# Macaron SwiGLU block with chunked sink attention and RMS norms

A Trainium2 kernel in raw Bass, and a series of changes to it. Each change is traced through the code, then its result is given.

The kernel runs a half-step SwiGLU block, chunked grouped-query attention with sinks, a second half-step SwiGLU block and a final RMS norm on `x_res`, which stays in SBUF. Most matmuls use operands split into a high and a low part: ScalarE writes the high part, VectorE subtracts to get the low part, and TensorE adds three passes in PSUM. Each norm squares on ScalarE and forms the reciprocal root on VectorE and ScalarE. GpSimd weighs into one of four `hn` slots, which is then scaled; VectorE's `finish` does both for the last norm's last two tiles. Except in the last norm, TensorE transposes the slot into a PSUM bank pair. The down, QKV and output-projection products go through a ring of four PSUM banks counted by `ring_full` and `ring_free`. Several buffers share SBUF regions, and every order between engines, and between dependent VectorE steps, is made by a counted semaphore.

## The kernel

This version passes the check below. Parts that the changes do not touch are left out, as marked.

~~~python
from contextlib import ExitStack
import concourse.bass as bass
from concourse import mybir
P = 128
T, D, F = 1024, 1024, 2816
TT, KD = T // P, D // P
HALF = 512
GROUP = 2 * P
GROUPS = F // GROUP
HEADS, KV_HEADS, DH, CHUNK = 16, 4, 64, 64
KV_DIM = KV_HEADS * DH
EPS = 1e-6
RING = 4
TURN_LAG = 3
F32, F32R = mybir.dt.float32, mybir.dt.float32r
ALU, ACT, AX = mybir.AluOpType, mybir.ActivationFunctionType, mybir.AxisListType
DOWN_UNITS = 2 * TT
QKV_UNITS = 4 + 10
O_UNITS = 32
R_FFN1 = 0
R_QKV = R_FFN1 + GROUPS * DOWN_UNITS
R_O = R_QKV + 2 * QKV_UNITS
R_FFN2 = R_O + 2 * O_UNITS
S_FFN1 = 0
S_QKV = S_FFN1 + 6 * GROUPS
S_O = S_QKV + 24
# ... lines 27 to 29 left out
QKV_TILES = [("v", 0, 0), ("v", 1, 0)] + [t for i in range(2)
                                          for t in [("k", i, 0)] + [("q", i, e) for e in range(4)]]
QKV_SLOT = [1, 3, 5]
Q_SLOT = {(0, 0): 4, (0, 1): 0, (1, 0): 2, (1, 1): 4}
SPLIT_AHEAD = [[16], [17], [18], [19, 20], [21], [22], [23], []]
# ... lines 35 to 38 left out
def turn_bank(m):
    return 4 + 2 * (m % 2) if m < N_FFN1 + TT else 2
# ... lines 41 to 43 left out
def trunk(nc, x, ffn1_norm, ffn1_w_gate, ffn1_w_up, ffn1_w_down, mix_norm, ffn2_norm,
# ... lines 45 to 53 left out
    def sb(name, region, shape, dt=F32, skip=0):
        return nc.alloc_sbuf_tensor_at(name, shape, dt, offset=place[region] + skip)
# ... lines 56 to 68 left out
    norm_w = sb("norm_w", "norm_w", [P, D])
    q_T = {key: sb(f"q_T{key[0]}{key[1]}", "w", [P, HALF // CHUNK, 4, CHUNK], skip=slot * 8192)
           for key, slot in Q_SLOT.items()}
    k_T = sb("k_T", "stage_u", [P, 2, T])
    v_at = sb("v_at", "act", [P, 2 * TT, KV_DIM])
    probs = sb("probs", "hn", [P, 4, 4, P])
    probs_T_hi = sb("probs_T_hi", "tmp", [P, 2, 4 * P], F32R, skip=4096)
    v_split = sb("v_split", "hn", [P, 2, 2, P], F32R, skip=2 * 4096)
    probs_T_lo = sb("probs_T_lo", "hn", [P, 2, 4 * P], F32R, skip=3 * 4096)
    b_o_row = sb("b_o_row", "tmp", [P, D], skip=4096)
    ident = sb("ident", "rest", [P, P])
    v_bias = sb("v_bias", "rest", [P, KV_DIM], skip=512)
    stat = sb("stat", "rest", [P, 6, 4], skip=1536)
    SS, VAR, RVAR, R0, CORR, RSTD = range(6)
    soft = sb("soft", "rest", [P, 5, 4, 4], skip=1536 + 96)
    TOP, NEG_MAX, SINK_ARG, SINK_EXP, SUM = range(5)
# ... lines 85 to 92 left out
    with ctx:
        def sem(name):
            return ctx.enter_context(nc.semaphore(name))
        def bank(name):
            return ctx.enter_context(nc.psum_tensor(name, [P, HALF], F32))
# ... lines 98 to 119 left out
        square_done = sem("square_done")
        var_done = sem("var_done")
        root_done = sem("root_done")
        rstd_done = sem("rstd_done")
        weighted = sem("weighted")
        hn_done = sem("hn_done")
        turned = sem("turned")
        hT_hi_done = sem("hT_hi_done")
        hT_ready = sem("hT_ready")
        dve_step = sem("dve_step")
        b_o_added = sem("b_o_added")
        v_shifted = sem("v_shifted")
        v_zeroed = sem("v_zeroed")
        scores_done = sem("scores_done")
        max_done = sem("max_done")
        exp_done = sem("exp_done")
        probs_zeroed = sem("probs_zeroed")
        inv_done = sem("inv_done")
        probs_ready = sem("probs_ready")
        probs_turned = sem("probs_turned")
        probs_T_hi_done = sem("probs_T_hi_done")
        probs_T_ready = sem("probs_T_ready")
        v_hi_done = sem("v_hi_done")
        v_split_done = sem("v_split_done")
        pv_done = sem("pv_done")
        o_hi_done = sem("o_hi_done")
        o_ready = sem("o_ready")
        wq_view = w_qkv[:, 0:HEADS * DH].rearrange("(k p) (i s e c) -> i s e p k c", p=P, i=2, s=2, e=4)
        wk_view = w_qkv[:, HEADS * DH:HEADS * DH + KV_DIM].rearrange("(k p) (i c) -> i p k c", p=P, i=2)
        wv_view = w_qkv[:, HEADS * DH + KV_DIM:].rearrange("(k p) (i c) -> i p k c", p=P, i=2)
# ... lines 150 to 152 left out
        def _(sp):
            def row_of(vector):
                return vector.rearrange("(o n) -> o n", o=1).broadcast_to([P, D])
            def load_norm(vector, norms_before):
                if norms_before:
                    sp.wait_ge(weighted, norms_before)
                sp.dma_start(norm_w[:, :], row_of(vector)).then_inc(norm_w_loaded, 16)
            def load_gate_up(gate, up, column):
                sp.dma_start(stage_g[:, :, :], gate[:, bass.ds(column, GROUP)].rearrange("(k p) c -> p k c", p=P)
# ... lines 162 to 221 left out
            for m in range(2):
                load_wo(m)
            sp.wait_ge(a_ready, U_FFN2)
            sp.dma_start(b_o_row[:, :], row_of(b_o)).then_inc(b_o_loaded, 16)
            for n in range(2, 24):
                load_qkv(n)
            load_norm(ffn2_norm, N_FFN2)
            for m in range(2, 16):
                load_wo(m)
            sp.wait_ge(scores_done, 32)
            load_gate_up(ffn2_w_gate, ffn2_w_up, 0)
            sp.wait_ge(split_done, S_FFN2)
            load_down(ffn2_w_down, 0)
            load_groups(ffn2_w_gate, ffn2_w_up, ffn2_w_down, S_FFN2)
            load_norm(final_norm, N_FINAL)
            for t in range(TT):
                sp.wait_ge(hn_done, N_FINAL + t + 1)
                sp.dma_start(out[t * P:(t + 1) * P, :], hn[:, t % 4, :]).then_inc(stored[t % 4], 16)
            for s in range(4):
                sp.wait_ge(stored[s], 16 * TT // 4)
        @block.gpsimd
        def _(pool):
            pool.memset(ident[:, :], 0.0).then_inc(ident_ready, 1)
            pool.wait_ge(ident_ready, 1)
            pool.affine_select(out=ident[:, :], in_=ident[:, :], compare_op=ALU.not_equal, fill=1.0,
                               base=0, pattern=[[-1, P]], channel_multiplier=1).then_inc(ident_ready, 1)
            def weigh(m):
                t = m % TT
                pool.wait_ge(norm_w_loaded, 16 * (m // TT + 1))
                if 4 <= m < N_FINAL + 4:
                    pool.wait_ge(turned, m - 3)
                pool.tensor_tensor(hn[:, m % 4, :], x_res[:, t, :], norm_w[:, :], ALU.mult).then_inc(weighted, 1)
            for t in range(TT):
                pool.wait_ge(x_loaded[t], 16)
                weigh(N_FFN1 + t)
            for t in range(TT):
                pool.wait_ge(ring_free, RING + R_QKV - 2 * (TT - 1 - t))
                weigh(N_MIX + t)
            pool.wait_ge(b_o_loaded, 16)
            for t in range(TT):
                pool.wait_ge(square_done, N_MIX + t + 1)
                pool.tensor_tensor(x_res[:, t, :], x_res[:, t, :], b_o_row[:, :], ALU.add).then_inc(b_o_added, 1)
            pool.wait_ge(ring_full, R_QKV)
            pool.memset(v_at[0:64, 0, :], 0.0).then_inc(v_zeroed, 1)
            for b in range(32):
                pool.wait_ge(inv_done, b + 1)
                if b in (0, 1, 8, 9):
                    pool.memset(probs[:, b % 4, 0:2, 0:CHUNK], 0.0).then_inc(probs_zeroed, 1)
                    pool.wait_ge(probs_zeroed, b + 1 if b < 8 else b - 5)
                pool.tensor_tensor(probs[:, b % 4], probs[:, b % 4],
                                   soft_inv[:, b % 4, :].rearrange("p (j o) -> p j o", o=1).broadcast_to([P, 4, P]),
                                   ALU.mult).then_inc(probs_ready, 1)
            pool.wait_ge(probs_turned, 32)
            for t in range(4):
                pool.wait_ge(ring_free, RING + R_O + O_UNITS)
                if t == 2:
                    pool.wait_ge(pv_done, 32)
                weigh(N_FFN2 + t)
            for t in range(4, TT):
                pool.wait_ge(ring_free, RING + R_FFN2 - 2 * (TT - 1 - t))
                weigh(N_FFN2 + t)
            for t in range(TT - 2):
                pool.wait_ge(ring_free, RING + R_FFN2 + GROUPS * DOWN_UNITS - 2 * (TT - 1 - t))
                if t >= 4:
                    pool.wait_ge(stored[t % 4], 16)
                weigh(N_FINAL + t)
        @block.tensor
        def _(pe):
            def three_passes(psum, parts, first, last):
                mm = None
                for n, ((w_hi, w_lo), (m_hi, m_lo)) in enumerate(parts):
                    for v, (lhs, rhs) in enumerate(((w_hi, m_hi), (w_hi, m_lo), (w_lo, m_hi))):
                        mm = pe.matmul(psum, lhs, rhs, start=(first and n == 0 and v == 0),
                                       stop=(last and n == len(parts) - 1 and v == 2))
                return mm
            def columns(slot, half, ks):
                return [((w_k[:, slot, 0, k, :], w_k[:, slot, 1, k, :]),
                         (hT[:, 0, k, half * HALF:(half + 1) * HALF], hT[:, 1, k, half * HALF:(half + 1) * HALF]))
                        for k in ks]
# ... lines 301 to 303 left out
            def turn(m):
                if m in (N_FFN1, N_MIX):
                    pe.wait_ge(ident_ready, 2) if m == N_FFN1 else pe.wait_ge(gate_up_free, 2 + U_FFN2)
                if m == N_FFN2:
                    pe.wait_ge(o_ready, 32)
                if m > N_FFN1 + TT:
                    pe.wait_ge(hT_ready, m)
                elif m >= 2:
                    pe.wait_ge(hT_ready, m - 1)
                pe.wait_ge(hn_done, m + 1)
                for k in range(KD):
                    mm = pe.transpose(banks[turn_bank(m) + k // 4][:, (k % 4) * P:(k % 4 + 1) * P],
                                      hn[:, m % 4, k * P:(k + 1) * P], ident[:, :])
                mm.then_inc(turned, 1)
            def first_gate_up(u0, s0, m0, turns):
                pe.wait_ge(hT_ready, m0 + 4)
                pe.wait_ge(gate_up_free, u0 + 1)
                for n in range(KD):
                    side, k = divmod(2 * n, KD)
                    if n in turns:
                        turn(m0 + turns[n])
                    if k == 0:
                        pe.wait_ge(split_done, s0 + 1 + side)
                    mm = three_passes(banks[side][:, :], columns(2 * side, 0, (k, k + 1)), k == 0, k + 2 == KD)
                mm.then_inc(gate_up_done, 1)
# ... lines 329 to 333 left out
            def down_unit(r0, u0, s0, i, t, dh):
                d = 2 * t + dh
                if d == 0:
                    pe.wait_ge(split_done, i * 6 + (s0 + 6))
                if dh == 0 and t % 4 == 0:
                    pe.wait_ge(a_ready, i * 4 + (u0 + 3 + t // 4))
                pe.wait_ge(ring_free, i * DOWN_UNITS + (r0 + d + 1))
                three_passes(banks[4 + (r0 + d) % RING][:, :],
                             [((a_T[:, 0, f, t * P:(t + 1) * P], a_T[:, 1, f, t * P:(t + 1) * P]),
                               (w[:, 4 + f, 0, dh * HALF:(dh + 1) * HALF], w[:, 4 + f, 1, dh * HALF:(dh + 1) * HALF]))
                              for f in range(2)], True, True).then_inc(ring_full, 1)
            def swiglu(r0, u0, s0, m_next):
                with pe.Fori(0, GROUPS - 1) as i:
                    gate_up_unit(u0, s0, i, 0, 1)
                    gate_up_unit(u0, s0, i, 1, 0)
                    gate_up_unit(u0, s0, i, 1, 1)
                    for t in range(TT):
                        for dh in range(2):
                            down_unit(r0, u0, s0, i, t, dh)
                    gate_up_unit(u0, s0, i, 0, 0, next_group=1)
                i = GROUPS - 1
                gate_up_unit(u0, s0, i, 0, 1)
                gate_up_unit(u0, s0, i, 1, 0)
                gate_up_unit(u0, s0, i, 1, 1)
                for t in range(TT):
                    for dh in range(2):
                        down_unit(r0, u0, s0, i, t, dh)
                    if m_next is not None and t >= TURN_LAG:
                        turn(m_next + t - TURN_LAG)
            for t in range(4):
                turn(N_FFN1 + t)
            first_gate_up(U_FFN1, S_FFN1, N_FFN1, {1: 4, 3: 5, 5: 6, 6: 7})
            pe.wait_ge(hT_ready, N_FFN1 + TT)
            swiglu(R_FFN1, U_FFN1, S_FFN1, N_MIX)
            def v_unit(half, j):
                r = R_QKV + half * QKV_UNITS + j
                if j == 0:
                    pe.wait_ge(hT_ready, N_MIX + 4 * half + 4)
                    pe.wait_ge(split_done, S_QKV + 12 * half + 2)
                pe.wait_ge(ring_free, r + 1)
                t = 4 * half + j
                slots = slice(QKV_SLOT[0], QKV_SLOT[1] + 1, QKV_SLOT[1] - QKV_SLOT[0])
                three_passes(banks[4 + r % RING][:, 0:KV_DIM],
                             [((hT[:, 0, k, t * P:(t + 1) * P], hT[:, 1, k, t * P:(t + 1) * P]),
                               (w_k[:, slots, 0, k, :], w_k[:, slots, 1, k, :]))
                              for k in range(KD)], True, True).then_inc(ring_full, 1)
            def qk_unit(half, j, part=None):
                r = R_QKV + half * QKV_UNITS + j + 2
                if part != 1:
# ... lines 383 to 403 left out
            def scores(u):
# ... lines 405 to 408 left out
                for s in range(2):
                    rows = slice(64 * s, 64 * s + 64)
                    for cc in range(2):
                        c = 2 * (4 * half + j) + cc
                        for pair in range(2):
# ... lines 414 to 419 left out
                            else:
                                mm = pe.matmul(banks[s][:, col:col + P], lhs,
                                               k_T[rows, i, 64 * (c - 1):64 * (c + 1)], start=True, stop=True)
                    mm.then_inc(scores_done, 1)
            def turn_probs(u):
                for s in range(2):
# ... lines 426 to 429 left out
                    else:
                        pe.wait_ge(hT_ready, N_MIX + TT)
                    for block_ in range(4):
                        mm = pe.transpose(banks[2 + s][:, block_ * P:(block_ + 1) * P], probs[:, b % 4, block_, :], ident[:, :])
                    mm.then_inc(probs_turned, 1)
            def times_v(u):
                pe.wait_ge(v_split_done, u + 1)
                for s in range(2):
                    pe.wait_ge(probs_T_ready, 2 * u + s + 1)
                    for cc in range(2):
                        cols = slice(cc * 256, (cc + 1) * 256)
                        mm = three_passes(banks[2 + s][:, cols],
                                          [((v_split[:, 0, cc, :], v_split[:, 1, cc, :]),
                                            (probs_T_hi[:, s, cols], probs_T_lo[:, s, cols]))], True, True)
                    mm.then_inc(pv_done, 1)
            for j in range(4):
                v_unit(0, j)
                if j < TURN_LAG:
                    turn(N_MIX + TT - TURN_LAG + j)
            for j in range(2, 12):
                qk_unit(0, j)
            pe.wait_ge(hT_ready, N_MIX + TT)
            for j in range(4):
                v_unit(1, j)
# ... lines 454 to 490 left out
        def _(act):
            def hi_of(stage, slot_view):
                act.activation(slot_view, stage, ACT.Copy).then_inc(hi_done, 1)
            def hi_gate_up(f):
                hi_of(stage_g[:, :, f * P:(f + 1) * P], w_k[:, f, 0])
                hi_of(stage_u[:, :, f * P:(f + 1) * P], w_k[:, 2 + f, 0])
            def hi_down():
                for f in range(2):
                    hi_of(stage_d[:, f, :], w[:, 4 + f, 0, :])
            def square(m):
                if m >= 4:
                    act.wait_ge(rstd_done, m - 3)
                if m >= 1:
                    act.wait_ge(square_done, m)
                act.activation(junk[:, :], x_res[:, m % TT, :], ACT.Square,
                               accum_out=stat[:, SS, m % 4:m % 4 + 1]).then_inc(square_done, 1)
            def root(m, tiles=1):
                act.wait_ge(var_done, m + tiles)
                act.activation(stat[:, R0, m % 4:m % 4 + tiles], stat[:, RVAR, m % 4:m % 4 + tiles],
                               ACT.Sqrt).then_inc(root_done, tiles)
            def scale(m):
                act.wait_ge(rstd_done, m + 1)
                act.wait_ge(weighted, m + 1)
                act.activation(hn[:, m % 4, :], hn[:, m % 4, :], ACT.Copy,
                               scale=stat[:, RSTD, m % 4:m % 4 + 1]).then_inc(hn_done, 1)
            def norm_back(m):
                t = m % TT
                act.wait_ge(turned, m + 1)
                for q in range(2):
                    act.activation(hT[:, 0, 4 * q:4 * q + 4, t * P:(t + 1) * P],
                                   banks[turn_bank(m) + q][:, :].rearrange("p (k c) -> p k c", k=4), ACT.Copy
                                   ).then_inc(hT_hi_done, 1)
            def hidden(u0, i, f, half):
                n = i * 4 + (u0 + 2 * f + half)
                act.wait_ge(gate_up_done, n + 1)
                act.wait_ge(gate_up_free, n + 1)
                act.activation(silu_g[:, half, :], banks[2 * half][:, :], ACT.Silu).then_inc(silu_done, 1)
                act.wait_ge(gate_up_free, n + 3)
                act.activation(a_T[:, 0, f, half * HALF:(half + 1) * HALF], a_full[:, half, :], ACT.Copy
                               ).then_inc(a_hi_done, 1)
            def swiglu(r0, u0, l0):
                with act.Fori(0, GROUPS - 1) as i:
                    hidden(u0, i, 0, 0)
                    hidden(u0, i, 0, 1)
                    act.wait_ge(gate_up_loaded, i * 32 + 32 * (l0 + 2))
                    hi_gate_up(0)
                    hidden(u0, i, 1, 0)
                    hidden(u0, i, 1, 1)
                    hi_gate_up(1)
                    act.wait_ge(down_loaded, i * 16 + 16 * (l0 + 2))
                    act.wait_ge(ring_full, i * DOWN_UNITS + (r0 + DOWN_UNITS))
                    hi_down()
                for f in range(2):
                    for half in range(2):
                        hidden(u0, GROUPS - 1, f, half)
            act.wait_ge(ring_free, RING)
            act.activation(stat[:, R0, 0:1], stat[:, RSTD, 0:1], ACT.Sqrt)
            for t in range(TT):
                act.wait_ge(x_loaded[t], 16)
                square(N_FFN1 + t)
                if t in (2, 3, 6, 7):
                    norm_back(N_FFN1 + t - 2)
                root(N_FFN1 + t)
                if t == 3:
                    act.wait_ge(first_loaded, 32)
                    hi_of(stage_g[:, :, 0:P], w_k[:, 0, 0])
                    norm_back(N_FFN1 + 2)
                    norm_back(N_FFN1 + 3)
                    hi_of(stage_u[:, :, 0:P], w_k[:, 2, 0])
            norm_back(N_FFN1 + TT - 2)
            act.wait_ge(gate_up_loaded, 32)
            hi_of(stage_g[:, :, P:2 * P], w_k[:, 1, 0])
            norm_back(N_FFN1 + TT - 1)
            hi_of(stage_u[:, :, P:2 * P], w_k[:, 3, 0])
            act.wait_ge(down_loaded, 16)
            hi_down()
            swiglu(R_FFN1, U_FFN1, 0)
            loads = [0, 0]
            def hi_qkv(n):
                loads[n % 2] += 32 if QKV_TILES[n % 12][0] == "q" else 16
                act.wait_ge(qkv_loaded[n % 2], loads[n % 2])
                if n < 3:
                    act.wait_ge(ring_full, R_QKV) if n == 2 else act.wait_ge(gate_up_done, U_FFN2)
                else:
                    act.wait_ge(ring_full, qkv_done(n - 3))
                hi_of(stage_qkv[:, n % 2], w_k[:, QKV_SLOT[n % 3], 0])
            for n in range(2):
# ... lines 578 to 621 left out
            def take_probs(u):
                for s in range(2):
                    b = 2 * u + s
                    act.wait_ge(probs_turned, b + 1)
                    if b >= 2:
                        act.wait_ge(pv_done, b - 1)
                    else:
                        act.wait_ge(b_o_added, TT)
                    act.activation(probs_T_hi[:, s, :], banks[2 + s][:, :], ACT.Copy).then_inc(probs_T_hi_done, 1)
            def v_hi(u):
                half, i, j = u // 8, u % 8 // 4, u % 4
                t = 4 * half + j
                act.wait_ge(v_shifted, 2 * t + 1)
                if u == 0:
                    act.wait_ge(v_zeroed, 1)
                    act.wait_ge(turned, N_MIX + TT)
                else:
                    act.wait_ge(pv_done, 2 * u)
                act.activation(v_split[:, 0, :, :], v_at[:, 2 * t:2 * t + 2, i * P:(i + 1) * P], ACT.Copy
                               ).then_inc(v_hi_done, 1)
            def take_outputs(u):
                half, i, j = u // 8, u % 8 // 4, u % 4
                t = 4 * half + j
                for s in range(2):
                    b = 2 * u + s
                    rows = slice(64 * s, 64 * s + 64)
                    act.wait_ge(pv_done, b + 1)
                    act.activation(
                        hT[rows, 0, 4 * i:4 * i + 4, t * P:(t + 1) * P].rearrange("p e (c q) -> p e c q", c=2),
                        banks[2 + s][rows, :].rearrange("p (c e q) -> p e c q", c=2, e=4), ACT.Copy
                    ).then_inc(o_hi_done, 1)
            def hi_wo(m):
                g = m // 2
                act.wait_ge(wo_loaded[m % 2], 32 * (m // 2 + 1))
                slot = o_slots(g)[m % 2]
                if g == 0:
                    act.wait_ge(ring_full, qkv_done(21 + m))
                elif g == 1:
                    act.wait_ge(scores_done, 16) if slot == 0 else act.wait_ge(ring_full, qkv_done(23))
                elif slot == 4 and g == 5:
                    act.wait_ge(scores_done, 32)
                else:
                    act.wait_ge(ring_full, R_O + 8 * (g - 1))
                hi_of(stage_d[:, m % 2, :], w[:, slot, 0, :])
            hi_qkv(15)
            for u in range(8):
                if u >= 2:
                    take_outputs(u - 2)
                if u >= 1:
                    v_hi(u - 1)
                exps(u)
                if u >= 1:
                    take_probs(u - 1)
                for n in SPLIT_AHEAD[u]:
                    hi_qkv(n)
                if u == 0:
                    shift_v(1)
                if u == 7:
                    hi_wo(0)
                    hi_wo(1)
            for u in range(8, 16):
                take_outputs(u - 2)
                v_hi(u - 1)
                exps(u)
                take_probs(u - 1)
                hi_wo(u - 6)
            take_outputs(14)
            v_hi(15)
            take_probs(15)
            hi_wo(10)
            hi_wo(11)
            act.wait_ge(ring_free, RING + R_O + O_UNITS)
            for t in range(4):
                square(N_FFN2 + t)
# ... lines 696 to 714 left out
                if t == 7:
                    norm_back(N_FFN2 + 4)
                act.wait_ge(ring_free, RING + R_FFN2 - 2 * (TT - 1 - t))
                square(N_FFN2 + t)
                if t > 4:
                    scale(N_FFN2 + t - 1)
            root(N_FFN2 + TT - 1)
            norm_back(N_FFN2 + 5)
            scale(N_FFN2 + TT - 1)
            norm_back(N_FFN2 + 6)
            norm_back(N_FFN2 + 7)
            act.wait_ge(ring_full, R_O + 8 * 7)
            hi_gate_up(1)
            act.wait_ge(down_loaded, 16 * (GROUPS + 1))
            act.wait_ge(ring_full, R_FFN2)
            hi_down()
            swiglu(R_FFN2, U_FFN2, GROUPS)
            for t in range(TT):
                if t >= 1:
                    root(N_FINAL + t - 1)
                act.wait_ge(ring_free, RING + R_FFN2 + GROUPS * DOWN_UNITS - 2 * (TT - 1 - t))
                square(N_FINAL + t)
                if 1 <= t < TT - 1:
                    scale(N_FINAL + t - 1)
            root(N_FINAL + TT - 1)
        @block.vector
        def _(dve):
            steps = [0]
            def step(ins):
                steps[0] += 1
                ins.then_inc(dve_step, 1)
                dve.wait_ge(dve_step, steps[0])
            def lo_of(n, stage, hi, lo):
                dve.wait_ge(hi_done, n + 1)
                dve.tensor_tensor(lo, stage, hi.bitcast(F32), ALU.subtract).then_inc(split_done, 1)
            def lo_gate_up(n, f):
                lo_of(n, stage_g[:, :, f * P:(f + 1) * P], w_k[:, f, 0], w_k[:, f, 1])
                lo_of(n + 1, stage_u[:, :, f * P:(f + 1) * P], w_k[:, 2 + f, 0], w_k[:, 2 + f, 1])
            def lo_down(n):
                for f in range(2):
                    lo_of(n + f, stage_d[:, f, :], w[:, 4 + f, 0, :], w[:, 4 + f, 1, :])
            def variance(m, tiles=1):
                c = slice(m % 4, m % 4 + tiles)
                dve.wait_ge(square_done, m + tiles)
                step(dve.tensor_scalar(stat[:, VAR, c], stat[:, SS, c], 1.0 / D, EPS, ALU.mult, ALU.add))
                dve.reciprocal(stat[:, RVAR, c], stat[:, VAR, c]).then_inc(var_done, tiles)
            def rstd(m, tiles=1):
                c = slice(m % 4, m % 4 + tiles)
                dve.wait_ge(root_done, m + tiles)
                if tiles == 1:
                    step(dve.scalar_tensor_tensor(out=stat[:, CORR, c], in0=stat[:, R0, c], scalar=stat[:, R0, c],
                                                  in1=stat[:, VAR, c], op0=ALU.mult, op1=ALU.mult))
                else:
                    step(dve.tensor_tensor(stat[:, CORR, c], stat[:, R0, c], stat[:, R0, c], ALU.mult))
                    step(dve.tensor_tensor(stat[:, CORR, c], stat[:, CORR, c], stat[:, VAR, c], ALU.mult))
                step(dve.tensor_scalar(stat[:, CORR, c], stat[:, CORR, c], -0.5, 1.5, ALU.mult, ALU.add))
                dve.tensor_tensor(stat[:, RSTD, c], stat[:, R0, c], stat[:, CORR, c], ALU.mult).then_inc(rstd_done, tiles)
            def scale(m):
                dve.wait_ge(rstd_done, m + 1)
                dve.wait_ge(weighted, m + 1)
                dve.tensor_scalar(hn[:, m % 4, :], hn[:, m % 4, :], stat[:, RSTD, m % 4:m % 4 + 1], None,
                                  ALU.mult).then_inc(hn_done, 1)
            def finish(m):
                t = m % TT
                dve.wait_ge(rstd_done, m + 1)
                dve.wait_ge(norm_w_loaded, 16 * (m // TT + 1))
                if t >= 4:
                    dve.wait_ge(stored[m % 4], 16 * (t // 4))
                dve.scalar_tensor_tensor(out=hn[:, m % 4, :], in0=x_res[:, t, :], scalar=stat[:, RSTD, m % 4:m % 4 + 1],
                                         in1=norm_w[:, :], op0=ALU.mult, op1=ALU.mult).then_inc(hn_done, 1)
            def norm_back(m):
                t = m % TT
                for q in range(2):
                    dve.wait_ge(hT_hi_done, 2 * m + q + 1)
                    ins = dve.tensor_tensor(hT[:, 1, 4 * q:4 * q + 4, t * P:(t + 1) * P],
                                            banks[turn_bank(m) + q][:, :].rearrange("p (k c) -> p k c", k=4),
                                            hT[:, 0, 4 * q:4 * q + 4, t * P:(t + 1) * P].bitcast(F32), ALU.subtract)
                ins.then_inc(hT_ready, 1)
            def hidden(u0, i, f, half):
                n = i * 4 + (u0 + 2 * f + half)
                dve.wait_ge(silu_done, n + 1)
                dve.tensor_tensor(a_full[:, half, :], silu_g[:, half, :], banks[2 * half + 1][:, :], ALU.mult
                                  ).then_inc(gate_up_free, 1)
                dve.wait_ge(a_hi_done, n + 1)
                cols = slice(half * HALF, (half + 1) * HALF)
                dve.tensor_tensor(a_T[:, 1, f, cols], a_full[:, half, :], a_T[:, 0, f, cols].bitcast(F32),
                                  ALU.subtract).then_inc(a_ready, 1)
            def add_to_x(r, bank_, t, dh, factor):
                dve.wait_ge(ring_full, r + 1)
                cols = x_res[:, t, dh * HALF:(dh + 1) * HALF]
                dve.scalar_tensor_tensor(out=cols, in0=banks[4 + bank_][:, :], scalar=factor, in1=cols,
                                         op0=ALU.mult, op1=ALU.add).then_inc(ring_free, 1)
            def add_down(r0, i, t):
                for dh in range(2):
                    add_to_x(i * DOWN_UNITS + (r0 + 2 * t + dh), (r0 + 2 * t + dh) % RING, t, dh, 0.5)
            def swiglu(r0, u0, s0):
                with dve.Fori(0, GROUPS - 1) as i:
                    hidden(u0, i, 0, 0)
                    hidden(u0, i, 0, 1)
                    lo_gate_up(i * 6 + (s0 + 6), 0)
                    hidden(u0, i, 1, 0)
                    hidden(u0, i, 1, 1)
                    add_down(r0, i, 0)
                    add_down(r0, i, 1)
                    lo_gate_up(i * 6 + (s0 + 8), 1)
                    for t in range(2, TT):
                        add_down(r0, i, t)
                    lo_down(i * 6 + (s0 + 10))
                for f in range(2):
                    for half in range(2):
                        hidden(u0, GROUPS - 1, f, half)
            dve.memset(stat[:, RSTD, 0:1], 1.0).then_inc(ring_free, RING)
            dve.memset(stat[:, RSTD, 1:2], 1.0).then_inc(gate_up_free, 2)
            for t in range(TT):
                variance(N_FFN1 + t)
                if t in (2, 3, 6, 7):
                    norm_back(N_FFN1 + t - 2)
                rstd(N_FFN1 + t)
                scale(N_FFN1 + t)
                if t == 3:
                    lo_of(S_FFN1, stage_g[:, :, 0:P], w_k[:, 0, 0], w_k[:, 0, 1])
                    norm_back(N_FFN1 + 2)
                    norm_back(N_FFN1 + 3)
                    lo_of(S_FFN1 + 1, stage_u[:, :, 0:P], w_k[:, 2, 0], w_k[:, 2, 1])
            norm_back(N_FFN1 + TT - 2)
            lo_of(S_FFN1 + 2, stage_g[:, :, P:2 * P], w_k[:, 1, 0], w_k[:, 1, 1])
            norm_back(N_FFN1 + TT - 1)
            lo_of(S_FFN1 + 3, stage_u[:, :, P:2 * P], w_k[:, 3, 0], w_k[:, 3, 1])
            lo_down(S_FFN1 + 4)
            dve.wait_ge(bias_loaded, 8 * 16)
            for cc in range(2):
                dve.tensor_scalar(neg_sink[:, :, :, 2 * cc:2 * cc + 2], sink_raw[:, :, :, :], -1.0, None, ALU.mult
                                  ).then_inc(sink_ready, 1)
            swiglu(R_FFN1, U_FFN1, S_FFN1)
            def lo_qkv(n):
                lo_of(S_QKV + n, stage_qkv[:, n % 2], w_k[:, QKV_SLOT[n % 3], 0], w_k[:, QKV_SLOT[n % 3], 1])
            def take_v(half, j):
                r = R_QKV + half * QKV_UNITS + j
                dve.wait_ge(ring_full, r + 1)
                dve.tensor_tensor(v_at[:, 2 * (4 * half + j) + 1, :], banks[4 + r % RING][:, 0:KV_DIM],
                                  v_bias[:, :], ALU.add).then_inc(ring_free, 1)
            def take_qk(half, j):
                r = R_QKV + half * QKV_UNITS + j + 2
                kind, i, e = QKV_TILES[j]
                dve.wait_ge(ring_full, r + 1)
                src = banks[4 + r % RING][:, :]
                if kind == "k":
                    ins = dve.tensor_scalar(k_T[:, i, half * HALF:(half + 1) * HALF], src, k_bias[:, i:i + 1], None,
                                            ALU.add)
                else:
                    ins = dve.tensor_scalar(q_T[half, i][:, :, e, :], src.rearrange("p (c q) -> p c q", q=CHUNK), q_bias[:, i, e:e + 1], DH ** -0.5,
                                            ALU.add, ALU.mult)
                ins.then_inc(ring_free, 1)
            for t in range(TT):
                if t >= 1:
                    variance(N_MIX + t - 1)
                add_down(R_FFN1, GROUPS - 1, t)
                if t == 0:
                    lo_qkv(0)
                    lo_qkv(1)
                if t >= TURN_LAG:
                    norm_back(N_MIX + t - TURN_LAG)
                if t >= 1:
                    rstd(N_MIX + t - 1)
            variance(N_MIX + TT - 1)
            rstd(N_MIX + TT - 1)
            for j in range(4):
                take_v(0, j)
                if j < TURN_LAG:
                    norm_back(N_MIX + TT - TURN_LAG + j)
                if j == 0:
                    lo_qkv(2)
            lo_qkv(3)
            for n in range(2, 12):
                lo_qkv(n + 2)
                take_qk(0, n)
            lo_qkv(14)
            def maxima(u):
                half, i, j = u // 8, u % 8 // 4, u % 4
                for s in range(2):
                    b = 2 * u + s
                    dve.wait_ge(scores_done, b + 1)
                    step(dve.tensor_reduce(soft[:, TOP, b % 4, :], banks[s][:, :].rearrange("p (j k) -> p j k", j=4),
                                           AX.X, ALU.max, negate=True))
                    step(dve.tensor_tensor(soft[:, NEG_MAX, b % 4, :], soft[:, TOP, b % 4, :], neg_sink[:, i, s, :],
                                           ALU.min))
                    dve.tensor_tensor(soft[:, SINK_ARG, b % 4, :], soft[:, NEG_MAX, b % 4, :], neg_sink[:, i, s, :],
                                      ALU.subtract).then_inc(max_done, 1)
            def inverses(u):
                for s in range(2):
                    b = 2 * u + s
                    dve.wait_ge(exp_done, b + 1)
                    step(dve.tensor_tensor(soft[:, SUM, b % 4, :], soft[:, SUM, b % 4, :], soft[:, SINK_EXP, b % 4, :],
                                           ALU.add))
                    dve.reciprocal(soft_inv[:, b % 4, :], soft[:, SUM, b % 4, :]).then_inc(inv_done, 1)
            def v_lo(u):
                half, i, j = u // 8, u % 8 // 4, u % 4
                t = 4 * half + j
                dve.wait_ge(v_hi_done, u + 1)
                dve.tensor_tensor(v_split[:, 1, :, :], v_at[:, 2 * t:2 * t + 2, i * P:(i + 1) * P],
                                  v_split[:, 0, :, :].bitcast(F32), ALU.subtract).then_inc(v_split_done, 1)
            def take_probs(u):
                for s in range(2):
                    dve.wait_ge(probs_T_hi_done, 2 * u + s + 1)
                    dve.tensor_tensor(probs_T_lo[:, s, :], banks[2 + s][:, :], probs_T_hi[:, s, :].bitcast(F32),
                                      ALU.subtract).then_inc(probs_T_ready, 1)
            def take_outputs(u):
                half, i, j = u // 8, u % 8 // 4, u % 4
                t = 4 * half + j
                for s in range(2):
                    b = 2 * u + s
                    rows = slice(64 * s, 64 * s + 64)
                    dve.wait_ge(o_hi_done, b + 1)
                    def heads(v):
                        return hT[rows, v, 4 * i:4 * i + 4, t * P:(t + 1) * P].rearrange("p e (c q) -> p e c q", c=2)
                    dve.tensor_tensor(heads(1), banks[2 + s][rows, :].rearrange("p (c e q) -> p e c q", c=2, e=4),
                                      heads(0).bitcast(F32), ALU.subtract).then_inc(o_ready, 1)
            def lo_wo(m):
                slot = o_slots(m // 2)[m % 2]
                lo_of(S_O + m, stage_d[:, m % 2, :], w[:, slot, 0, :], w[:, slot, 1, :])
            def add_o(half, n):
                r = R_O + half * O_UNITS + n
                add_to_x(r, r % RING, 4 * half + n % 8 // 2, n % 2, 1.0)
            for j in range(4):
                take_v(1, j)
            lo_qkv(15)
            tile = 2
            for u in range(8):
                maxima(u)
                if u >= 2:
                    take_outputs(u - 2)
                if u >= 1:
                    v_lo(u - 1)
                if u % 4 == 0:
                    take_qk(1, tile)
                    tile += 1
                inverses(u)
                if u >= 1:
                    take_probs(u - 1)
                for n in SPLIT_AHEAD[u]:
                    lo_qkv(n)
                take_qk(1, tile)
                tile += 1
                if u == 7:
                    lo_wo(0)
                    lo_wo(1)
            dve.wait_ge(b_o_added, TT)
            for u in range(8, 16):
                maxima(u)
                take_outputs(u - 2)
                v_lo(u - 1)
                n = 4 * (u - 8)
                add_o(0, n)
                add_o(0, n + 1)
                inverses(u)
                take_probs(u - 1)
                lo_wo(u - 6)
                add_o(0, n + 2)
                add_o(0, n + 3)
            take_outputs(14)
            v_lo(15)
            for n in range(4):
                add_o(1, n)
            take_probs(15)
            lo_wo(10)
            lo_wo(11)
            for n in range(4, 8):
                add_o(1, n)
            variance(N_FFN2, 4)
            add_o(1, 8)
            take_outputs(15)
            rstd(N_FFN2, 4)
            for n in range(9, 24):
                add_o(1, n)
                if n in (12, 13):
                    lo_wo(n)
                if n in (16, 19):
                    norm_back(N_FFN2 + (n - 16) // 3)
                if n in (20, 21):
# ... lines 994 to 1014 left out
            for t in range(TT):
                if t >= 1:
                    variance(N_FINAL + t - 1)
                add_down(R_FFN2, GROUPS - 1, t)
                if t >= 1:
                    rstd(N_FINAL + t - 1)
                if t == TT - 1:
                    finish(N_FINAL + t - 1)
            variance(N_FINAL + TT - 1)
            rstd(N_FINAL + TT - 1)
            finish(N_FINAL + TT - 1)
_SHAPES = {
    "x": [T, D], "ffn1_norm": [D], "ffn1_w_gate": [D, F], "ffn1_w_up": [D, F], "ffn1_w_down": [F, D],
    "mix_norm": [D], "ffn2_norm": [D], "ffn2_w_gate": [D, F], "ffn2_w_up": [D, F], "ffn2_w_down": [F, D],
# ... lines 1029 to 1031 left out
def kernel(**inputs):
# ... lines 1033 to 1038 left out
    for name, shape in _SHAPES.items():
        arrays[f"in_{name}"] = np.ascontiguousarray(inputs[name]).reshape(shape)
        args.append(nc.dram_tensor(f"in_{name}", shape, F32, kind="ExternalInput").ap())
    args.append(nc.dram_tensor("out_dram", [T, D], F32, kind="ExternalOutput").ap())
# ... lines 1043 to 1046 left out
~~~

## The check

Each version is built for the chip and then run in the instruction-level simulator with its race detector on. The run must end, and the outputs must be finite and agree with the reference within bounds. A version can fail by a data race (a PSUM bank conflict among them), a semaphore race, a deadlock, NaN or inf, wrong values, a read of memory that it has not written, or a refusal by the build. The simulator fills memory that was never written with NaN and refuses most reads of bytes that still belong to an earlier tile.

## Change 1, to the kernel above

~~~diff
--- before.py
+++ after.py
@@ -72,9 +72,7 @@
     k_T = sb("k_T", "stage_u", [P, 2, T])
     v_at = sb("v_at", "act", [P, 2 * TT, KV_DIM])
     probs = sb("probs", "hn", [P, 4, 4, P])
-    probs_T_hi = sb("probs_T_hi", "tmp", [P, 2, 4 * P], F32R, skip=4096)
-    v_split = sb("v_split", "hn", [P, 2, 2, P], F32R, skip=2 * 4096)
-    probs_T_lo = sb("probs_T_lo", "hn", [P, 2, 4 * P], F32R, skip=3 * 4096)
+    probs_T = sb("probs_T", "tmp", [P, 2, 4 * P], skip=4096)
     b_o_row = sb("b_o_row", "tmp", [P, D], skip=4096)
     ident = sb("ident", "rest", [P, P])
     v_bias = sb("v_bias", "rest", [P, KV_DIM], skip=512)
@@ -137,10 +135,7 @@
         inv_done = sem("inv_done")
         probs_ready = sem("probs_ready")
         probs_turned = sem("probs_turned")
-        probs_T_hi_done = sem("probs_T_hi_done")
         probs_T_ready = sem("probs_T_ready")
-        v_hi_done = sem("v_hi_done")
-        v_split_done = sem("v_split_done")
         pv_done = sem("pv_done")
         o_hi_done = sem("o_hi_done")
         o_ready = sem("o_ready")
@@ -274,8 +269,6 @@
             pool.wait_ge(probs_turned, 32)
             for t in range(4):
                 pool.wait_ge(ring_free, RING + R_O + O_UNITS)
-                if t == 2:
-                    pool.wait_ge(pv_done, 32)
                 weigh(N_FFN2 + t)
             for t in range(4, TT):
                 pool.wait_ge(ring_free, RING + R_FFN2 - 2 * (TT - 1 - t))
@@ -433,14 +426,18 @@
                         mm = pe.transpose(banks[2 + s][:, block_ * P:(block_ + 1) * P], probs[:, b % 4, block_, :], ident[:, :])
                     mm.then_inc(probs_turned, 1)
             def times_v(u):
-                pe.wait_ge(v_split_done, u + 1)
+                half, i, j = u // 8, u % 8 // 4, u % 4
                 for s in range(2):
-                    pe.wait_ge(probs_T_ready, 2 * u + s + 1)
+                    b = 2 * u + s
+                    pe.wait_ge(probs_T_ready, b + 1)
+                    if s == 0:
+                        pe.wait_ge(v_shifted, 2 * (4 * half + j) + 1)
+                        if u == 0:
+                            pe.wait_ge(v_zeroed, 1)
                     for cc in range(2):
-                        cols = slice(cc * 256, (cc + 1) * 256)
-                        mm = three_passes(banks[2 + s][:, cols],
-                                          [((v_split[:, 0, cc, :], v_split[:, 1, cc, :]),
-                                            (probs_T_hi[:, s, cols], probs_T_lo[:, s, cols]))], True, True)
+                        c = 2 * (4 * half + j) + cc
+                        mm = pe.matmul(banks[2 + s][:, cc * 256:(cc + 1) * 256], v_at[:, c, i * P:(i + 1) * P],
+                                       probs_T[:, s, cc * 256:(cc + 1) * 256], start=True, stop=True)
                     mm.then_inc(pv_done, 1)
             for j in range(4):
                 v_unit(0, j)
@@ -627,18 +624,7 @@
                         act.wait_ge(pv_done, b - 1)
                     else:
                         act.wait_ge(b_o_added, TT)
-                    act.activation(probs_T_hi[:, s, :], banks[2 + s][:, :], ACT.Copy).then_inc(probs_T_hi_done, 1)
-            def v_hi(u):
-                half, i, j = u // 8, u % 8 // 4, u % 4
-                t = 4 * half + j
-                act.wait_ge(v_shifted, 2 * t + 1)
-                if u == 0:
-                    act.wait_ge(v_zeroed, 1)
-                    act.wait_ge(turned, N_MIX + TT)
-                else:
-                    act.wait_ge(pv_done, 2 * u)
-                act.activation(v_split[:, 0, :, :], v_at[:, 2 * t:2 * t + 2, i * P:(i + 1) * P], ACT.Copy
-                               ).then_inc(v_hi_done, 1)
+                    act.activation(probs_T[:, s, :], banks[2 + s][:, :], ACT.Copy).then_inc(probs_T_ready, 1)
             def take_outputs(u):
                 half, i, j = u // 8, u % 8 // 4, u % 4
                 t = 4 * half + j
@@ -667,8 +653,6 @@
             for u in range(8):
                 if u >= 2:
                     take_outputs(u - 2)
-                if u >= 1:
-                    v_hi(u - 1)
                 exps(u)
                 if u >= 1:
                     take_probs(u - 1)
@@ -681,12 +665,10 @@
                     hi_wo(1)
             for u in range(8, 16):
                 take_outputs(u - 2)
-                v_hi(u - 1)
                 exps(u)
                 take_probs(u - 1)
                 hi_wo(u - 6)
             take_outputs(14)
-            v_hi(15)
             take_probs(15)
             hi_wo(10)
             hi_wo(11)
@@ -907,17 +889,6 @@
                     step(dve.tensor_tensor(soft[:, SUM, b % 4, :], soft[:, SUM, b % 4, :], soft[:, SINK_EXP, b % 4, :],
                                            ALU.add))
                     dve.reciprocal(soft_inv[:, b % 4, :], soft[:, SUM, b % 4, :]).then_inc(inv_done, 1)
-            def v_lo(u):
-                half, i, j = u // 8, u % 8 // 4, u % 4
-                t = 4 * half + j
-                dve.wait_ge(v_hi_done, u + 1)
-                dve.tensor_tensor(v_split[:, 1, :, :], v_at[:, 2 * t:2 * t + 2, i * P:(i + 1) * P],
-                                  v_split[:, 0, :, :].bitcast(F32), ALU.subtract).then_inc(v_split_done, 1)
-            def take_probs(u):
-                for s in range(2):
-                    dve.wait_ge(probs_T_hi_done, 2 * u + s + 1)
-                    dve.tensor_tensor(probs_T_lo[:, s, :], banks[2 + s][:, :], probs_T_hi[:, s, :].bitcast(F32),
-                                      ALU.subtract).then_inc(probs_T_ready, 1)
             def take_outputs(u):
                 half, i, j = u // 8, u % 8 // 4, u % 4
                 t = 4 * half + j
@@ -943,14 +914,10 @@
                 maxima(u)
                 if u >= 2:
                     take_outputs(u - 2)
-                if u >= 1:
-                    v_lo(u - 1)
                 if u % 4 == 0:
                     take_qk(1, tile)
                     tile += 1
                 inverses(u)
-                if u >= 1:
-                    take_probs(u - 1)
                 for n in SPLIT_AHEAD[u]:
                     lo_qkv(n)
                 take_qk(1, tile)
@@ -962,20 +929,16 @@
             for u in range(8, 16):
                 maxima(u)
                 take_outputs(u - 2)
-                v_lo(u - 1)
                 n = 4 * (u - 8)
                 add_o(0, n)
                 add_o(0, n + 1)
                 inverses(u)
-                take_probs(u - 1)
                 lo_wo(u - 6)
                 add_o(0, n + 2)
                 add_o(0, n + 3)
             take_outputs(14)
-            v_lo(15)
             for n in range(4):
                 add_o(1, n)
-            take_probs(15)
             lo_wo(10)
             lo_wo(11)
             for n in range(4, 8):
~~~

The probabilities-times-V product becomes one plain fp32 matmul per chunk on `probs_T` and `v_at`, and the hi/lo split buffers, their semaphores and the ScalarE and VectorE split work go. Two things are to be checked: whether the `v_shifted` and `v_zeroed` waits in `times_v` cover every write of the `v_at` slots read, and whether each buffer reuse ordered by the removed waits, `soft_inv` and `hn` included, stays ordered.

All eight `take_v` calls, which write the odd `v_at` slots, precede `maxima(0)` on VectorE, hence every `inv_done` behind the probabilities. For the even slots, `times_v(u)` waits for `v_shifted` at 2t + 1, t = `4 * half + j`: the count on which the removed `v_hi(u)` read these same slots 2t and 2t + 1. ScalarE's other earlier waits reach TensorE through `probs_T_ready`. The zeroed rows lie in slot 0, read at u = 0 and u = 4, both behind the `v_zeroed` wait. Every write is covered.

`take_probs` refills half s of `probs_T` after `pv_done >= b - 1`, so after block b - 2's product; blocks 0 and 1 wait for `b_o_added`. `inverses(u)` rewrites the `soft_inv` slots of u - 2, but `take_outputs(u - 2)` comes first, and its `o_hi_done` follows `pv_done`, `probs_T_ready`, `probs_turned` and GpSimd's multiply.

In `hn`, `probs` fills 8192 bytes, slots 0 and 1, released by `probs_turned` at 32. Slots 2 and 3 hold no attention buffer now, and `weigh` waits for `turned` at m - 3. Every reuse stays ordered.

Verdict: it passes the check.

Result: the version passed the check.

## Change 2, to the kernel above

~~~diff
--- before.py
+++ after.py
@@ -280,7 +280,7 @@
             for t in range(4, TT):
                 pool.wait_ge(ring_free, RING + R_FFN2 - 2 * (TT - 1 - t))
                 weigh(N_FFN2 + t)
-            for t in range(TT - 2):
+            for t in range(TT - 1):
                 pool.wait_ge(ring_free, RING + R_FFN2 + GROUPS * DOWN_UNITS - 2 * (TT - 1 - t))
                 if t >= 4:
                     pool.wait_ge(stored[t % 4], 16)
@@ -360,9 +360,29 @@
                         down_unit(r0, u0, s0, i, t, dh)
                     if m_next is not None and t >= TURN_LAG:
                         turn(m_next + t - TURN_LAG)
-            for t in range(4):
+            for t in range(3):
                 turn(N_FFN1 + t)
-            first_gate_up(U_FFN1, S_FFN1, N_FFN1, {1: 4, 3: 5, 5: 6, 6: 7})
+            pe.wait_ge(gate_up_free, U_FFN1 + 1)
+            for part in range(2):
+                cols = slice(256 * part, 256 * part + 256)
+                pe.wait_ge(hT_ready, N_FFN1 + 2 * part + 2)
+                pe.wait_ge(split_done, S_FFN1 + 1)
+                for k0 in (0, 4):
+                    if part == 0 and k0 == 4:
+                        turn(N_FFN1 + 3)
+                    three_passes(banks[0][:, cols],
+                                 [((w_k[:, 0, 0, k, :], w_k[:, 0, 1, k, :]), (hT[:, 0, k, cols], hT[:, 1, k, cols]))
+                                  for k in range(k0, k0 + 4)], k0 == 0, k0 == 4)
+            pe.wait_ge(split_done, S_FFN1 + 2)
+            for k in range(0, KD, 2):
+                if k == 4:
+                    turn(N_FFN1 + 4)
+                if k == 6:
+                    turn(N_FFN1 + 5)
+                mm = three_passes(banks[1][:, :], columns(2, 0, (k, k + 1)), k == 0, k + 2 == KD)
+            mm.then_inc(gate_up_done, 1)
+            turn(N_FFN1 + 6)
+            turn(N_FFN1 + 7)
             pe.wait_ge(hT_ready, N_FFN1 + TT)
             swiglu(R_FFN1, U_FFN1, S_FFN1, N_MIX)
             def v_unit(half, j):
@@ -545,19 +565,23 @@
                         hidden(u0, GROUPS - 1, f, half)
             act.wait_ge(ring_free, RING)
             act.activation(stat[:, R0, 0:1], stat[:, RSTD, 0:1], ACT.Sqrt)
-            for t in range(TT):
+            for t in range(4):
                 act.wait_ge(x_loaded[t], 16)
                 square(N_FFN1 + t)
-                if t in (2, 3, 6, 7):
+                if t >= 2:
                     norm_back(N_FFN1 + t - 2)
                 root(N_FFN1 + t)
-                if t == 3:
-                    act.wait_ge(first_loaded, 32)
-                    hi_of(stage_g[:, :, 0:P], w_k[:, 0, 0])
-                    norm_back(N_FFN1 + 2)
-                    norm_back(N_FFN1 + 3)
-                    hi_of(stage_u[:, :, 0:P], w_k[:, 2, 0])
-            norm_back(N_FFN1 + TT - 2)
+            act.wait_ge(first_loaded, 32)
+            hi_of(stage_g[:, :, 0:P], w_k[:, 0, 0])
+            norm_back(N_FFN1 + 2)
+            norm_back(N_FFN1 + 3)
+            hi_of(stage_u[:, :, 0:P], w_k[:, 2, 0])
+            for t in range(4, TT):
+                act.wait_ge(x_loaded[t], 16)
+                square(N_FFN1 + t)
+            root(N_FFN1 + 4, 4)
+            for t in range(4, TT - 1):
+                norm_back(N_FFN1 + t)
             act.wait_ge(gate_up_loaded, 32)
             hi_of(stage_g[:, :, P:2 * P], w_k[:, 1, 0])
             norm_back(N_FFN1 + TT - 1)
@@ -737,6 +761,7 @@
                 if 1 <= t < TT - 1:
                     scale(N_FINAL + t - 1)
             root(N_FINAL + TT - 1)
+            scale(N_FINAL + TT - 2)
         @block.vector
         def _(dve):
             steps = [0]
@@ -825,18 +850,23 @@
                         hidden(u0, GROUPS - 1, f, half)
             dve.memset(stat[:, RSTD, 0:1], 1.0).then_inc(ring_free, RING)
             dve.memset(stat[:, RSTD, 1:2], 1.0).then_inc(gate_up_free, 2)
-            for t in range(TT):
+            for t in range(4):
                 variance(N_FFN1 + t)
-                if t in (2, 3, 6, 7):
+                if t >= 2:
                     norm_back(N_FFN1 + t - 2)
+                if t == 3:
+                    lo_of(S_FFN1, stage_g[:, :, 0:P], w_k[:, 0, 0], w_k[:, 0, 1])
                 rstd(N_FFN1 + t)
                 scale(N_FFN1 + t)
-                if t == 3:
-                    lo_of(S_FFN1, stage_g[:, :, 0:P], w_k[:, 0, 0], w_k[:, 0, 1])
-                    norm_back(N_FFN1 + 2)
-                    norm_back(N_FFN1 + 3)
-                    lo_of(S_FFN1 + 1, stage_u[:, :, 0:P], w_k[:, 2, 0], w_k[:, 2, 1])
-            norm_back(N_FFN1 + TT - 2)
+            norm_back(N_FFN1 + 2)
+            norm_back(N_FFN1 + 3)
+            lo_of(S_FFN1 + 1, stage_u[:, :, 0:P], w_k[:, 2, 0], w_k[:, 2, 1])
+            variance(N_FFN1 + 4, 4)
+            rstd(N_FFN1 + 4, 4)
+            scale(N_FFN1 + 4)
+            for t in range(5, TT):
+                scale(N_FFN1 + t)
+                norm_back(N_FFN1 + t - 1)
             lo_of(S_FFN1 + 2, stage_g[:, :, P:2 * P], w_k[:, 1, 0], w_k[:, 1, 1])
             norm_back(N_FFN1 + TT - 1)
             lo_of(S_FFN1 + 3, stage_u[:, :, P:2 * P], w_k[:, 3, 0], w_k[:, 3, 1])
@@ -1018,8 +1048,6 @@
                 add_down(R_FFN2, GROUPS - 1, t)
                 if t >= 1:
                     rstd(N_FINAL + t - 1)
-                if t == TT - 1:
-                    finish(N_FINAL + t - 1)
             variance(N_FINAL + TT - 1)
             rstd(N_FINAL + TT - 1)
             finish(N_FINAL + TT - 1)
~~~

The first norm and gate/up phase is regrouped, with tiles 4 to 7 sharing one statistics batch and `banks[0]` filled in two column halves, and the last norm's tile `TT - 2` moves from `finish` to `scale`. Two things are to be checked: whether both halves of `banks[0]` hold complete sums at `gate_up_done`, and whether `hn_done` reaches each count SP awaits only after that tile's `hn` write.

Part 0 fills columns 0 to 255 of `banks[0]` with 8 × 3 = 24 matmuls, `start` on the first only, after `hT_ready` shows tiles 0 and 1. Part 1 waits for four tiles and does the same for columns 256 to 511. Its `start` clears the whole bank's written-bits, yet the Trainium skill's PSUM page says that data stays, and part 0's group is closed. `turn(N_FFN1 + 3)` writes banks 6 and 7. Matmuls complete in program order, so `gate_up_done` follows both complete halves.

In the last norm, ScalarE scales tiles 0 to 5, leaving `hn_done` at `N_FINAL` + 6. It then runs `root(N_FINAL + TT - 1)` and `scale(N_FINAL + TT - 2)`. That root releases VectorE's `rstd` and `finish` of tile 7. `scale` waits on `rstd_done` and `weighted`; `finish` waits on `rstd_done`, `norm_w_loaded` and `stored`. Neither waits for the other.

Either engine can therefore raise `hn_done` to `N_FINAL` + 7. SP's wait at t = 6 can pass on tile 7's increment and store `hn[:, 2, :]` before ScalarE has scaled it.

Verdict: it fails with a semaphore race.

Result: the version failed with a semaphore race.

~~~text
SemaphoreRace: SP (I-301) waits for semaphore $138 hn_done >= 31, which can be met by Activation (I-5100) (incremented it to 31) and also by DVE (I-6610) (incremented it to 32): on hardware the wait may pass after either.
~~~

## Change 3, on top of change 1

~~~diff
--- before.py
+++ after.py
@@ -854,18 +854,17 @@
                 if t == 0:
                     lo_qkv(0)
                     lo_qkv(1)
+                if t >= 1:
+                    rstd(N_MIX + t - 1)
                 if t >= TURN_LAG:
                     norm_back(N_MIX + t - TURN_LAG)
-                if t >= 1:
-                    rstd(N_MIX + t - 1)
-            variance(N_MIX + TT - 1)
+                variance(N_MIX + t)
             rstd(N_MIX + TT - 1)
+            lo_qkv(2)
             for j in range(4):
                 take_v(0, j)
                 if j < TURN_LAG:
                     norm_back(N_MIX + TT - TURN_LAG + j)
-                if j == 0:
-                    lo_qkv(2)
             lo_qkv(3)
             for n in range(2, 12):
                 lo_qkv(n + 2)
@@ -947,7 +946,10 @@
             add_o(1, 8)
             take_outputs(15)
             rstd(N_FFN2, 4)
-            for n in range(9, 24):
+            for n in range(9, 32):
+                if n >= 24 and n % 2 == 0:
+                    add_o(1, n)
+                    continue
                 add_o(1, n)
                 if n in (12, 13):
                     lo_wo(n)
~~~

On VectorE, `rstd` moves ahead of `norm_back` and `variance(N_MIX + t)` closes each iteration of the mix-norm loop, `lo_qkv(2)` moves earlier, and the `add_o` loop runs to 32. Two things are to be checked: whether `var_done` rises exactly once per tile, as `root` counts it, and whether each `add_o(1, n)` unit is added to `x_res` and counted in `ring_free` exactly once.

`variance(N_MIX + t - 1)` still opens each iteration from t = 1, and `variance(N_MIX + t)` now closes each one. Seven tiles get two calls and the last gets one: 15 increments of `var_done` for 8 tiles. At the end of t = 0, `dve.reciprocal` reads the tile's `VAR` column without a `step`. The next VectorE instruction, at t = 1, is the repeated `tensor_scalar` writing that column. Its only wait is `square_done`, which ScalarE raises; nothing before this write makes VectorE wait for the reciprocal. That write races with the read.

The rewritten value is identical, so on a chip the harm lies in the count. The second call raises `var_done` to `N_MIX` + 2, and `root(N_MIX + 1)` can pass before `variance(N_MIX + 1)` has written its `RVAR`.

Pool's wait on `RING + R_FFN2` at t = 7 needs all 64 O units. Before the diff, the printed calls gave 32 + 24 = 56, so the other eight are taken elsewhere, and no `add_o` is removed. Units 24 to 31 are now added and counted twice. This second fault comes after attention; the race comes first, in the mix norm.

Verdict: it fails with a data race.

Result: the version failed with a data race.

~~~text
RaceCondition: Single-core race (core 0)
WRITE(stat_73) without proper synchronization with prior op READ(stat_73) which is DVE instruction #388, but this WRITE is only synchronized with DVE instructions through #387.
Prior Instruction I-5202 : DVE Reciprocal wait:S[dve_step]>=25 out=[dt.float32@stat_73_set+8:[[24, 128], [1, 1]]] in=[dt.float32@stat_73_set+4:[[24, 128], [1, 1]]]  update:S[var_done]++1
Current Instruction I-5204 : DVE TensorScalarPtr wait:S[square_done]>=9 out=[dt.float32@stat_73_set+4:[[24, 128], [1, 1]]] in=[dt.float32@stat_73_set:[[24, 128], [1, 1]], 0.0009765625, 0.000001] op0=AluOpType.mult reverse0=False op1=AluOpType.add reverse1=False apply_transpose=False is_tensor_scalar_addr=False is_scalar_tensor_tensor=False is_tensor_tensor_scan=False negate_second_output=False  update:S[dve_step]++1
~~~

## Change 4, to the kernel above

~~~diff
--- before.py
+++ after.py
@@ -718,25 +718,22 @@
                 square(N_FFN2 + t)
                 if t > 4:
                     scale(N_FFN2 + t - 1)
-            root(N_FFN2 + TT - 1)
+                root(N_FFN2 + t)
+            scale(N_FFN2 + TT - 1)
+            norm_back(N_FFN2 + 4)
             norm_back(N_FFN2 + 5)
-            scale(N_FFN2 + TT - 1)
+            act.wait_ge(ring_full, R_O + 8 * 7)
+            hi_gate_up(1)
             norm_back(N_FFN2 + 6)
             norm_back(N_FFN2 + 7)
-            act.wait_ge(ring_full, R_O + 8 * 7)
-            hi_gate_up(1)
             act.wait_ge(down_loaded, 16 * (GROUPS + 1))
             act.wait_ge(ring_full, R_FFN2)
             hi_down()
             swiglu(R_FFN2, U_FFN2, GROUPS)
             for t in range(TT):
-                if t >= 1:
-                    root(N_FINAL + t - 1)
                 act.wait_ge(ring_free, RING + R_FFN2 + GROUPS * DOWN_UNITS - 2 * (TT - 1 - t))
                 square(N_FINAL + t)
-                if 1 <= t < TT - 1:
-                    scale(N_FINAL + t - 1)
-            root(N_FINAL + TT - 1)
+                root(N_FINAL + t)
         @block.vector
         def _(dve):
             steps = [0]
@@ -787,7 +784,7 @@
                 for q in range(2):
                     dve.wait_ge(hT_hi_done, 2 * m + q + 1)
                     ins = dve.tensor_tensor(hT[:, 1, 4 * q:4 * q + 4, t * P:(t + 1) * P],
-                                            banks[turn_bank(m) + q][:, :].rearrange("p (k c) -> p k c", k=4),
+                                            banks[2 + q][:, :].rearrange("p (k c) -> p k c", k=4),
                                             hT[:, 0, 4 * q:4 * q + 4, t * P:(t + 1) * P].bitcast(F32), ALU.subtract)
                 ins.then_inc(hT_ready, 1)
             def hidden(u0, i, f, half):
@@ -826,20 +823,20 @@
             dve.memset(stat[:, RSTD, 0:1], 1.0).then_inc(ring_free, RING)
             dve.memset(stat[:, RSTD, 1:2], 1.0).then_inc(gate_up_free, 2)
             for t in range(TT):
+                if t >= 1:
+                    rstd(N_FFN1 + t - 1)
+                    scale(N_FFN1 + t - 1)
                 variance(N_FFN1 + t)
-                if t in (2, 3, 6, 7):
+                if t >= 2:
                     norm_back(N_FFN1 + t - 2)
-                rstd(N_FFN1 + t)
-                scale(N_FFN1 + t)
-                if t == 3:
-                    lo_of(S_FFN1, stage_g[:, :, 0:P], w_k[:, 0, 0], w_k[:, 0, 1])
-                    norm_back(N_FFN1 + 2)
-                    norm_back(N_FFN1 + 3)
-                    lo_of(S_FFN1 + 1, stage_u[:, :, 0:P], w_k[:, 2, 0], w_k[:, 2, 1])
+                if t == 2:
+                    lo_gate_up(S_FFN1, 0)
+                if t == 6:
+                    lo_gate_up(S_FFN1 + 2, 1)
+            rstd(N_FFN1 + TT - 1)
+            scale(N_FFN1 + TT - 1)
             norm_back(N_FFN1 + TT - 2)
-            lo_of(S_FFN1 + 2, stage_g[:, :, P:2 * P], w_k[:, 1, 0], w_k[:, 1, 1])
             norm_back(N_FFN1 + TT - 1)
-            lo_of(S_FFN1 + 3, stage_u[:, :, P:2 * P], w_k[:, 3, 0], w_k[:, 3, 1])
             lo_down(S_FFN1 + 4)
             dve.wait_ge(bias_loaded, 8 * 16)
             for cc in range(2):
~~~

The change reorders ScalarE's second-FFN and final norm work, drops its final `scale` calls, reads `banks[2 + q]` in VectorE's `norm_back`, and moves `lo_gate_up` into VectorE's first-norm loop. Two things are to be checked: whether `banks[2 + q]` is where `turn` wrote each tile that `norm_back` reads, and whether ScalarE can raise the `hi_done` counts `lo_gate_up` awaits without later VectorE work.

`turn(m)` writes `banks[turn_bank(m) + k // 4]`, and for the first eight tiles `turn_bank` gives 4 or 6. Tile 0 therefore goes to banks 4 and 5, and ScalarE's `norm_back` still reads it there. VectorE's `norm_back` now reads banks 2 and 3. Up to then TensorE has transposed only into banks 4 to 7, and the products of `first_gate_up` fill only banks 0 and 1, after `hT_ready` reaches 4.

VectorE gets to that read: at t = 2 it has run `scale` for tiles 0 and 1 and `variance(N_FFN1 + 2)`, TensorE has turned tile 0, and ScalarE has raised `hT_hi_done`. `norm_back(N_FFN1)` then subtracts from a bank that nothing has written, while `hT_ready` is still 0.

The other place holds a second fault. At t = 2, `lo_gate_up(S_FFN1, 0)` needs `hi_done` at 1. ScalarE's first `hi_of` stands behind `root(N_FFN1 + 3)`, which needs `var_done` at 4, and VectorE raises that only at t = 3. This circle would stop both engines, but `norm_back` precedes `lo_gate_up` in the same iteration, so the unwritten read is met first.

Verdict: it reads memory that it has not written, or goes out of bounds.

Result: the version read memory that it had not written, or went out of bounds.

~~~text
RuntimeError: Attempt to read data for psum tensor bank2 (id: 3) accessed memory that's uninitialized
~~~

## Change 5, to the kernel above

~~~diff
--- before.py
+++ after.py
@@ -280,7 +280,7 @@
             for t in range(4, TT):
                 pool.wait_ge(ring_free, RING + R_FFN2 - 2 * (TT - 1 - t))
                 weigh(N_FFN2 + t)
-            for t in range(TT - 2):
+            for t in range(TT - 1):
                 pool.wait_ge(ring_free, RING + R_FFN2 + GROUPS * DOWN_UNITS - 2 * (TT - 1 - t))
                 if t >= 4:
                     pool.wait_ge(stored[t % 4], 16)
@@ -360,9 +360,29 @@
                         down_unit(r0, u0, s0, i, t, dh)
                     if m_next is not None and t >= TURN_LAG:
                         turn(m_next + t - TURN_LAG)
-            for t in range(4):
+            for t in range(3):
                 turn(N_FFN1 + t)
-            first_gate_up(U_FFN1, S_FFN1, N_FFN1, {1: 4, 3: 5, 5: 6, 6: 7})
+            pe.wait_ge(gate_up_free, U_FFN1 + 1)
+            for part in range(2):
+                cols = slice(256 * part, 256 * part + 256)
+                pe.wait_ge(hT_ready, N_FFN1 + 2 * part + 2)
+                pe.wait_ge(split_done, S_FFN1 + 1)
+                for k0 in (0, 4):
+                    if part == 0 and k0 == 4:
+                        turn(N_FFN1 + 3)
+                    three_passes(banks[0][:, cols],
+                                 [((w_k[:, 0, 0, k, :], w_k[:, 0, 1, k, :]), (hT[:, 0, k, cols], hT[:, 1, k, cols]))
+                                  for k in range(k0, k0 + 4)], k0 == 0, k0 == 4)
+            pe.wait_ge(split_done, S_FFN1 + 2)
+            for k in range(0, KD, 2):
+                if k == 4:
+                    turn(N_FFN1 + 4)
+                if k == 6:
+                    turn(N_FFN1 + 5)
+                mm = three_passes(banks[1][:, :], columns(2, 0, (k, k + 1)), k == 0, k + 2 == KD)
+            mm.then_inc(gate_up_done, 1)
+            turn(N_FFN1 + 6)
+            turn(N_FFN1 + 7)
             pe.wait_ge(hT_ready, N_FFN1 + TT)
             swiglu(R_FFN1, U_FFN1, S_FFN1, N_MIX)
             def v_unit(half, j):
@@ -545,19 +565,27 @@
                         hidden(u0, GROUPS - 1, f, half)
             act.wait_ge(ring_free, RING)
             act.activation(stat[:, R0, 0:1], stat[:, RSTD, 0:1], ACT.Sqrt)
-            for t in range(TT):
+            for t in range(4):
                 act.wait_ge(x_loaded[t], 16)
                 square(N_FFN1 + t)
-                if t in (2, 3, 6, 7):
+                if t >= 2:
                     norm_back(N_FFN1 + t - 2)
                 root(N_FFN1 + t)
-                if t == 3:
-                    act.wait_ge(first_loaded, 32)
-                    hi_of(stage_g[:, :, 0:P], w_k[:, 0, 0])
-                    norm_back(N_FFN1 + 2)
+            act.wait_ge(first_loaded, 32)
+            hi_of(stage_g[:, :, 0:P], w_k[:, 0, 0])
+            norm_back(N_FFN1 + 2)
+            norm_back(N_FFN1 + 3)
+            hi_of(stage_u[:, :, 0:P], w_k[:, 2, 0])
+            for t in range(4, TT):
+                act.wait_ge(x_loaded[t], 16)
+                square(N_FFN1 + t)
+                if t == 5:
+                    hi_of(stage_u[:, :, 0:P], w_k[:, 2, 0])
+                if t == 6:
                     norm_back(N_FFN1 + 3)
-                    hi_of(stage_u[:, :, 0:P], w_k[:, 2, 0])
-            norm_back(N_FFN1 + TT - 2)
+            root(N_FFN1 + 4, 4)
+            for t in range(4, TT - 1):
+                norm_back(N_FFN1 + t)
             act.wait_ge(gate_up_loaded, 32)
             hi_of(stage_g[:, :, P:2 * P], w_k[:, 1, 0])
             norm_back(N_FFN1 + TT - 1)
@@ -737,6 +765,7 @@
                 if 1 <= t < TT - 1:
                     scale(N_FINAL + t - 1)
             root(N_FINAL + TT - 1)
+            scale(N_FINAL + TT - 2)
         @block.vector
         def _(dve):
             steps = [0]
@@ -825,18 +854,23 @@
                         hidden(u0, GROUPS - 1, f, half)
             dve.memset(stat[:, RSTD, 0:1], 1.0).then_inc(ring_free, RING)
             dve.memset(stat[:, RSTD, 1:2], 1.0).then_inc(gate_up_free, 2)
-            for t in range(TT):
+            for t in range(4):
                 variance(N_FFN1 + t)
-                if t in (2, 3, 6, 7):
+                if t >= 2:
                     norm_back(N_FFN1 + t - 2)
+                if t == 3:
+                    lo_of(S_FFN1, stage_g[:, :, 0:P], w_k[:, 0, 0], w_k[:, 0, 1])
                 rstd(N_FFN1 + t)
                 scale(N_FFN1 + t)
-                if t == 3:
-                    lo_of(S_FFN1, stage_g[:, :, 0:P], w_k[:, 0, 0], w_k[:, 0, 1])
-                    norm_back(N_FFN1 + 2)
-                    norm_back(N_FFN1 + 3)
-                    lo_of(S_FFN1 + 1, stage_u[:, :, 0:P], w_k[:, 2, 0], w_k[:, 2, 1])
-            norm_back(N_FFN1 + TT - 2)
+            norm_back(N_FFN1 + 2)
+            norm_back(N_FFN1 + 3)
+            lo_of(S_FFN1 + 1, stage_u[:, :, 0:P], w_k[:, 2, 0], w_k[:, 2, 1])
+            variance(N_FFN1 + 4, 4)
+            rstd(N_FFN1 + 4, 4)
+            scale(N_FFN1 + 4)
+            for t in range(5, TT):
+                scale(N_FFN1 + t)
+                norm_back(N_FFN1 + t - 1)
             lo_of(S_FFN1 + 2, stage_g[:, :, P:2 * P], w_k[:, 1, 0], w_k[:, 1, 1])
             norm_back(N_FFN1 + TT - 1)
             lo_of(S_FFN1 + 3, stage_u[:, :, P:2 * P], w_k[:, 3, 0], w_k[:, 3, 1])
@@ -1018,8 +1052,6 @@
                 add_down(R_FFN2, GROUPS - 1, t)
                 if t >= 1:
                     rstd(N_FINAL + t - 1)
-                if t == TT - 1:
-                    finish(N_FINAL + t - 1)
             variance(N_FINAL + TT - 1)
             rstd(N_FINAL + TT - 1)
             finish(N_FINAL + TT - 1)
~~~

The first norm and gate/up phase is regrouped, with `hi_of` and `norm_back` calls inside ScalarE's loop over tiles 4 to 7, and the last norm's tile `TT - 2` moves from `finish` to `scale`. Two things are to be checked: whether `hi_done` and `hT_hi_done` counts match the writes VectorE awaits, and whether `hn_done` reaches each count SP awaits only after that tile's `hn` write.

ScalarE calls `hi_of(stage_u[:, :, 0:P], w_k[:, 2, 0])` twice: after `norm_back(N_FFN1 + 3)` and again at t = 5. The first call raises `hi_done` to 2 and releases VectorE's `lo_of(S_FFN1 + 1, ...)`, which reads `w_k[:, 2, 0]`. The second call has no wait of its own. ScalarE's newest knowledge of VectorE is `turned` at 4, which follows `scale(N_FFN1 + 3)`; the two `norm_back` calls and the `lo_of` come after that. The second write races with the read.

It repeats the same values, but the counts also shift. It lifts `hi_done` to 3, so `lo_of(S_FFN1 + 2, ...)` can read `w_k[:, 1, 0]` before ScalarE fills it. The repeated `norm_back(N_FFN1 + 3)` lifts `hT_hi_done` to 10, the count meant for tile 4.

In the last norm, ScalarE's `scale(N_FINAL + TT - 2)` and VectorE's `finish(N_FINAL + TT - 1)` both follow the last `root`, and neither waits for the other. Either can raise `hn_done` to `N_FINAL` + 7, so SP can store tile 6 early. That second fault lies in the kernel's last phase; the race is met in its first.

Verdict: it fails with a data race.

Result: the version failed with a data race.

~~~text
RaceCondition: Single-core race (core 0)
WRITE(w_51) without proper synchronization with prior op READ(w_51) which is DVE instruction #36, but this WRITE is only synchronized with DVE instructions through #31.
Prior Instruction I-5180 : DVE TensorTensor wait:S[hi_done]>=2 out=[dt.float32r@w_51_set+5120:[[12288, 128], [1, 1024]]] in=[dt.float32@stage_u_53_set:[[2048, 128], [256, 8], [1, 128]], dt.float32@w_51_set+4096:[[12288, 128], [1, 1024]]] op=AluOpType.subtract  update:S[split_done]++1
Current Instruction I-4075 : ACT Activation out=[dt.float32r@w_51_set+4096:[[12288, 128], [1, 1024]]] in=[dt.float32@stage_u_53_set:[[2048, 128], [256, 8], [1, 128]], 0, 1, 0] func=ActivationFunctionType.Copy  update:S[hi_done]++1
~~~
